# A change to a kernel

A Trainium2 kernel in raw Bass. Each change is traced through the code before it is run; then its result is given, and at the end why.

## The inputs

From the reference program:

~~~python
D_MODEL = 1024
BATCH = 1
SEQ = 128
DEPTH = 4
DEC_BATCH = 1
DEC_SEQ = 512
PAST_LEN = 128
GRID_W = 64
N_MIXERS = 3
N_HEADS = 16
N_KV_HEADS = 4
HEAD_DIM = D_MODEL // N_HEADS
Q_PER_KV = N_HEADS // N_KV_HEADS
QKV_DIM = (N_HEADS + 2 * N_KV_HEADS) * HEAD_DIM
WINDOW = 128
BLOCK = 128
ROPE_THETA = 10000.0
POOL_WINDOWS = (2, 4, 8, 16)
N_POOL_GROUPS = 4
POOL_GROUP_DIM = D_MODEL // N_POOL_GROUPS
N_FFT_GROUPS = 4
FFT_GROUP_DIM = D_MODEL // N_FFT_GROUPS
D_FF = ((8 * D_MODEL // 3 + 127) // 128) * 128
CONV_W = 3
EPS = 1e-6
NEG_INF = -1e30
N_ATTN_LAYERS = (DEPTH + 2) // 3
N_POOL_LAYERS = (DEPTH + 1) // 3
N_FFT_LAYERS = DEPTH // 3
kernel_name = 'hybrid_diffusion_prefix_trunk_step'
_drawn_inputs = setup_inputs
def setup_inputs(seed: int = 0) -> dict:
    key = jax.random.key(seed)
    ks = jax.random.split(key, 24)
    def nrm(k, shape, scale=1.0):
        return jax.random.normal(k, shape, jnp.float32) * scale
    cache_shape = (DEC_BATCH, N_ATTN_LAYERS, PAST_LEN, N_KV_HEADS, HEAD_DIM)
    return {
        'x_prompt': nrm(ks[0], (BATCH, SEQ, D_MODEL)),
        'x_sample': nrm(ks[1], (DEC_BATCH, DEC_SEQ, D_MODEL)),
        'cache_k': nrm(ks[2], cache_shape),
        'cache_v': nrm(ks[3], cache_shape),
        'c': nrm(ks[4], (DEC_BATCH, D_MODEL)),
        'c_ctx': nrm(ks[5], (D_MODEL,)),
        'norm_mix': 1.0 + nrm(ks[6], (DEPTH, D_MODEL), 0.1),
        'norm_ffn': 1.0 + nrm(ks[7], (DEPTH, D_MODEL), 0.1),
        'ada_w': nrm(ks[8], (DEPTH, D_MODEL, 6 * D_MODEL), 0.5 * D_MODEL ** -0.5),
        'ada_b': nrm(ks[9], (DEPTH, 6 * D_MODEL), 0.02),
        'attn_w_qkv': nrm(ks[10], (N_ATTN_LAYERS, D_MODEL, QKV_DIM), D_MODEL ** -0.5),
        'attn_q_norm': 1.0 + nrm(ks[11], (N_ATTN_LAYERS, HEAD_DIM), 0.1),
        'attn_k_norm': 1.0 + nrm(ks[12], (N_ATTN_LAYERS, HEAD_DIM), 0.1),
        'attn_sink': nrm(ks[13], (N_ATTN_LAYERS, N_HEADS)),
        'attn_w_o': nrm(ks[14], (N_ATTN_LAYERS, N_HEADS * HEAD_DIM, D_MODEL), (N_HEADS * HEAD_DIM) ** -0.5),
        'pool_w': nrm(ks[15], (N_POOL_LAYERS, N_POOL_GROUPS, POOL_GROUP_DIM, POOL_GROUP_DIM), POOL_GROUP_DIM ** -0.5),
        'pool_scale': 1.0 + nrm(ks[16], (N_POOL_LAYERS, D_MODEL), 0.1),
        'fnet_w': nrm(ks[17], (N_FFT_LAYERS, D_MODEL, D_MODEL), D_MODEL ** -0.5),
        'ffn_w_in': nrm(ks[18], (DEPTH, D_MODEL, 2 * D_FF), D_MODEL ** -0.5),
        'ffn_conv_w': nrm(ks[19], (DEPTH, CONV_W, 2 * D_FF), CONV_W ** -0.5),
        'ffn_conv_b': nrm(ks[20], (DEPTH, 2 * D_FF), 0.02),
        'ffn_w_out': nrm(ks[21], (DEPTH, D_FF, D_MODEL), D_FF ** -0.5),
    }
def setup_inputs(seed=0):
    import zlib
    import numpy as np
    out = dict(_drawn_inputs(seed))
    spreads = {}
    factors = {'cache_k': 3.174, 'attn_q_norm': 8.0, 'attn_sink': 8.0, 'ffn_conv_b': 5.079}
    for name, (base, spread) in spreads.items():
        noise = np.random.default_rng([zlib.crc32(name.encode()), seed]).standard_normal(out[name].shape)
        drawn = base * np.exp(spread * noise) if base else spread * noise
        out[name] = __import__('jax').numpy.asarray(drawn.astype(out[name].dtype))
    for name, factor in factors.items():
        out[name] = (out[name] * factor).astype(out[name].dtype)
    return out
~~~

## The kernel

This version passes the check below. Parts that the changes do not touch are left out, as marked.

~~~python
from contextlib import ExitStack
import numpy as np
import concourse.bass as bass
from concourse import mybir
F32 = mybir.dt.float32
F32R = mybir.dt.float32r
ALU = mybir.AluOpType
ACT = mybir.ActivationFunctionType
P = 128
D = 1024
KT = D // P
LAT, CTX = 512, 128
LAT0, CTX0 = 1, 514
NT = 642
TAIL = 256
MAIN = NT - TAIL
DEPTH = 4
KINDS = ("attn", "pool", "fnet", "attn")
HD = 64
NHEADS = 16
FCH = 258
FEVEN = FCH + CTX
ONE_BANKS = (7, 0, 1, 2, 3)
# ... lines 24 to 27 left out
AW = 256
NCH = 6 * D // AW
CT = AW // P
# ... lines 31 to 37 left out
MIX_UNITS = {"attn": 20, "pool": 0, "fnet": 8}
FFN_UNITS = 2 * (2 * HALF + KT)
FIRST_CHUNKS = 2 * D // AW
# ... lines 41 to 47 stand in the diff
DOWN_PAIRS = (8, 6)
HALF_TURNS = UP_ROWS + DOWN_PAIRS[0]
LAYER_TURNS = HALF_TURNS + UP_ROWS + DOWN_PAIRS[1]
SECOND_TILE = UP_ROWS + 2 * DOWN_PAIRS[0]
COND_COLS = 62
ROW_COLS = 32
SHIFT_AT = (0, CTX0 - 1)
SHIFTS = slice(0, CTX0, CTX0 - 1)
# ... lines 56 to 60 left out
class Chain:
    def __init__(self, eng, sem):
        self.eng, self.sem, self.n, self.off = eng, sem, 0, 0
    def link(self, ins):
        self.n += 1
        ins.then_inc(self.sem, 1)
        self.eng.wait_ge(self.sem, self.n + self.off)
# ... lines 68 to 72 left out
def build(nc, t):
    with ExitStack() as ctx:
        def sb(name, shape, dt=F32, stack=None):
            return (stack or ctx).enter_context(nc.sbuf_tensor(name, shape, dt))
        def sem(name):
            return ctx.enter_context(nc.semaphore(name))
# ... lines 79 to 84 left out
        ada_w = [sb(f"ada_w{s}", [P, KT, AW]) for s in range(2)]
# ... lines 86 to 103 left out
        ident = sb("ident", [P, P])
# ... lines 105 to 107 left out
        tail = [sb(f"tail{s}", [P, TAIL]) for s in range(2)]
        rstd = sb("rstd", [P, NT])
# ... lines 110 to 121 left out
        with ExitStack() as a:
# ... lines 123 to 125 left out
            scaled = [sb(f"scaled{s}", [P, NT], F32, a) for s in range(2)]
# ... lines 127 to 166 left out
        with ExitStack() as a:
            first_w = [sb(f"first_w{c}", [P, KT, AW], F32, a) for c in range(2, FIRST_CHUNKS)]
        stage_store = sb("stage_store", [P, 64 * 256 + 64])
        assert stage_store is not None and tmp_store is not None
        ps = ctx.enter_context(nc.psum_tensor("ps", [P, 8, 512], F32))
        INV_LAT, INV_CTX = 4, 5
        SUMS = slice(256, 266)
        ADA_APART = ps[:, 6, 0:AW], ps[:, 7, 0:CT * ROW_COLS]
        ADA_SHARED = ps[:, 7, 0:AW], ps[:, 7, AW:AW + CT * ROW_COLS]
        Q0, K0, V0 = 4, 2, 0
        const_in = sem("const_in")
        x_in = [sem(f"x_in{n}") for n in range(len(X_PARTS))]
# ... lines 179 to 184 stand in the diff
        hi_made = sem("hi_made")
        lo_made = sem("lo_made")
        unit_done = sem("unit_done")
# ... lines 188 to 190 left out
        taken = [sem(f"taken{s}") for s in range(2)]
# ... lines 192 to 214 left out
        first_in = [sem(f"first_in{c}") for c in range(2, FIRST_CHUNKS)]
# ... lines 216 to 271 left out
        def wait_taken(eng, u):
            eng.wait_ge(taken[u % 2], u // 2 + 1)
# ... lines 274 to 281 left out
        def explicit(layer, second):
            return KINDS[layer] in ("pool", "fnet") and not second
        def z_product(s):
            return ps[:].rearrange("p b n -> p (b n)")[:, (4 + 2 * s) * 512:(4 + 2 * s) * 512 + 5 * P]
        units = []
        for layer, kind in enumerate(KINDS):
# ... lines 288 to 304 left out
        TOKEN_BLOCKS = [LAT0 + P * n for n in range(LAT // P)] + [CTX0]
        KEYS = ((128, 384), (0, 384), (0, 384), (128, 384), (128, 256))
        FIRST_KEYS = (0, 0, 1, 2, 4)
        CACHED = (384, 384, 384, 0)
# ... lines 309 to 315 left out
        def down_row(s):
            return ada_w[s][:].rearrange("p k c -> p (k c)").rearrange("p (a c) -> p a c", a=2)
        def first_chunk(p):
            return (p + FIRST_PAIRS) % FIRST_CHUNKS
# ... lines 320 to 327 stand in the diff
        @block.sync
        def _(sp):
            def load_unit(u, par, k, src):
                if not isinstance(u, int) or u >= 2:
                    sp.wait_ge(lo_made, u - 1)
                sp.dma_start(w_raw[par][:, 0:k, :], src).then_inc(raw_in[par], 16)
            def load_units(u0, n):
                for u in range(u0, u0 + n):
                    k, arr, row = units[u]
                    load_unit(u, u % 2, k, arr[row].rearrange("p (k c) -> p k c", k=k))
            def load_chunk(c, par, src):
                if not isinstance(c, int) or c >= 2:
                    sp.wait_ge(ada_mm, c - 1)
                sp.dma_start(ada_w[par][:], src).then_inc(ada_in[par], 16)
# ... lines 342 to 361 left out
            load_units(0, 2)
# ... lines 363 to 367 left out
            load_first(3)
            for dst, src in CONSTS:
# ... lines 370 to 375 stand in the diff
            for layer, kind in enumerate(KINDS):
                u0 = UNIT0[layer]
                if layer and kind != "pool":
                    load_units(u0, 2)
                    sp.wait_ge(unit_done, u0)
# ... lines 381 to 384 left out
                        sp.dma_start(dst, src).then_inc(stage_in, 16)
                elif kind == "fnet":
# ... lines 387 to 393 stand in the diff
                    if kind == "attn" and n == 13:
                        sp.wait_ge(qk_ready, 10 * (a + 1))
# ... lines 396 to 398 left out
                        if layer == 0:
                            for c in range(FIRST_CHUNKS + 2, NCH):
# ... lines 401 to 404 left out
                for half in range(2):
                    ub = u0 + MIX_UNITS[kind] + half * (2 * HALF + KT)
# ... lines 407 to 411 left out
                    for n in range(2 * HALF):
                        load_units(ub + n, 1)
                        if kind == "pool" and not half and n == 1:
                            sp.wait_ge(row_used, turns_in(layer, 0) + 1)
                            sp.dma_start(ada_w[0][:], t["w_pool"]).then_inc(w_pool_in, 16)
# ... lines 417 to 420 left out
                    if more and half == 0:
                        if kind == "pool":
                            sp.wait_ge(pool_done, KT)
                        if layer == 0:
                            sp.wait_ge(ada_mm, NCH)
# ... lines 426 to 434 left out
        def _(pool):
# ... lines 436 to 445 left out
            pool.memset(rstd[:], 1.0).then_inc(setup_done, 1)
            pool.memset(h[:, :, :, SHIFTS].rearrange("p k t c -> p (k t) c").bitcast(F32), 0.0).then_inc(setup_done, 1)
            for layer in range(DEPTH):
                for second in (False, True):
                    m = 2 * layer + second
                    for kk in range(1, KT):
# ... lines 452 to 456 left out
                        else:
                            pool.tensor_tensor(sq_sum[:], sq_sum[:], sq[kk % 2][:], ALU.add).then_inc(sq_added, 1)
                    if KINDS[layer] == "attn" and not second:
# ... lines 460 to 464 left out
                        for w in range(w0, w0 + 40):
# ... lines 466 to 473 left out
                            pool.tensor_tensor(prob[w % 3][:, :, end:end + 1].rearrange("p h c -> p (h c)"),
                                               sink[:, a, head:head + 5:4], q_rms[:, tile, nb, :],
                                               ALU.mult).then_inc(sink_put, 1)
        @block.tensor
        def _(pe):
            def products(par, kk, b, first, last, plain=False):
                main, wide = ps[:, 2 * par, 0:MAIN], ps[:, 2 * par + 1, :]
                wh, wl = w_hi[par][:, kk, :], w_lo[par][:, kk, :]
                if plain:
                    for n, (w, part) in enumerate(((wh, 0), (wh, 1), (wl, 0))):
                        pe.matmul(main, w, b[:, part, 0:MAIN], start=(first and n == 0), stop=(last and n == 2))
                        mm = pe.matmul(wide[:, 0:TAIL], w, b[:, part, MAIN:NT], start=(first and n == 0),
                                       stop=(last and n == 2))
                    return mm
                pe.matmul(main, wh, b[:, 0, 0:MAIN], start=first, stop=False)
                pe.matmul(main, wh, b[:, 1, 0:MAIN], start=False, stop=False)
                pe.matmul(wide, wh, b[:, :, MAIN:NT], start=first, stop=last, skip_group_check=True)
                pe.matmul(main, wl, b[:, 0, 0:MAIN], start=False, stop=last)
                return pe.matmul(wide[:, 0:TAIL], wl, b[:, 0, MAIN:NT], start=False, stop=last,
                                 skip_group_check=True)
            def unit(u, par, k, rhs, ready=None, prior=None, middle=None, at=None, frees=False, plain=False):
                pe.wait_ge(lo_made, u + 1)
                if prior is None or not isinstance(prior, int) or prior > 0:
                    pe.wait_ge(taken[par], prior)
                for kk in range(k):
# ... lines 499 to 502 left out
                    mm = products(par, kk, rhs(kk), kk == 0, kk == k - 1, plain)
                    if frees and kk < k - 1:
                        mm.then_inc(h_free, 1)
                mm.then_inc(unit_done, 1)
            def first_units(u, layer, second):
# ... lines 508 to 511 left out
                unit(u, 0, KT, h_tiles, made, u // 2, lambda: sum_squares(layer, second), 6)
                if KINDS[layer] == "pool":
                    pe.wait_ge(pool_taken, KT)
                unit(u + 1, 1, KT, h_tiles, None, u // 2, lambda: turn_back(rms_base(layer, second)), 3)
            def h_tiles(kk):
                return h[:, kk, :, :]
            def f_tiles(kk):
                return f[:, kk, :, :]
            def first_tile(s, kk):
# ... lines 521 to 537 stand in the diff
            def block_sums(src, sel, cols, first=True, last=True):
                for tb in range(5):
                    at = TOKEN_BLOCKS[tb]
                    c0 = SUMS.start + 2 * tb
                    mm = pe.matmul(ps[:, INV_CTX, c0:c0 + cols], src[:, at:at + P], sel,
                                   start=first and (last or tb == 0), stop=last, skip_group_check=first != last)
                return mm
            def turn_back(r, cols=1):
                pe.wait_ge(inv_made, r + 1)
                for tb in range(5):
                    out = ps[:, INV_LAT, tb * P:(tb + 1) * P] if tb < 4 else ps[:, INV_CTX, 0:P]
# ... lines 549 to 557 stand in the diff
                pe.wait_ge(sq_added, (KT - 1) * (m + 1) - lone)
                if m:
# ... lines 560 to 566 left out
                keep_warm(4, ps[:, 7, 3 * P:4 * P])
                pe.wait_ge(sq_added, (KT - 1) * (m + 1))
                block_sums(sq[(KT - 1) % 2], ones[:], 1, first=False).then_inc(sum_done, 1)
                keep_warm(3, ps[:, 7, 3 * P:4 * P])
# ... lines 571 to 581 left out
            def chunk_turn(c):
                return c // 2 if c < 2 else c // 2 - (FIRST_CHUNKS - 2) // 2
            def ada_multiply(batch, b, par, turn, out=ADA_APART):
                if 2 <= batch < FIRST_BATCHES:
                    weights = first_w[batch + b - 2]
                    pe.wait_ge(first_in[batch + b - 2], 16)
                else:
                    weights = ada_w[par]
                    pe.wait_ge(ada_in[par], turn * 16 + 16)
                first = isinstance(b, int) and b == 0
                if first and batch:
                    pe.wait_ge(ada_row, batch)
                    pe.wait_ge(ada_done, batch)
                for r in range(2):
                    for j in range(4):
                        mm = pe.matmul(out[0][32 * j:32 * j + 32, :],
                                       cond_act[:, 4 * r + j, bass.ds(b * 2, ROW_COLS)],
                                       weights[:, 4 * r + j, :], start=(first and r == 0), stop=(r == 1),
                                       skip_group_check=True)
                mm.then_inc(ada_mm, 1)
            def ada_turn(batch, out=ADA_APART):
                pe.wait_ge(ada_row, batch + 1)
                for n in range(CT):
                    mm = pe.matmul(out[1][:, n * ROW_COLS:(n + 1) * ROW_COLS], ada_rows[:, n * P:(n + 1) * P],
                                   pick[:], start=True, stop=True)
                mm.then_inc(ada_col, 1)
            pe.wait_ge(setup_done, N_SETUP)
# ... lines 609 to 634 stand in the diff
            pe.wait_ge(shift_put, 1)
            for layer, kind in enumerate(KINDS):
                u0 = UNIT0[layer]
                if explicit(layer, False):
                    sum_squares(layer, False)
                    turn_back(rms_base(layer, False))
                    keep_warm(IDLE_TILES[kind], ps[:, 7, 3 * P:4 * P])
                if kind == "attn":
                    a = layer // 3
                    if layer:
                        first_units(u0, layer, False)
                    for n in range(2, 12):
                        unit(u0 + n, n % 2, KT, h_tiles, None, (u0 + n) // 2,
# ... lines 648 to 650 left out
                        if n in (5, 8):
# ... lines 652 to 655 left out
                            for tb in range(5):
                                at = TOKEN_BLOCKS[tb]
                                mm = pe.transpose(ps[:, 6 + tb // 4, (tb % 4) * P:(tb % 4 + 1) * P],
                                                  qkv[:, V0 + v, at:at + P], ident[:])
                            mm.then_inc(v_turned, 1)
# ... lines 661 to 663 left out
                    def scores(w):
# ... lines 665 to 668 left out
                        if w - w0 < 2:
                            wait_taken(pe, u0 + 10 + w - w0)
                        pe.wait_ge(qk_ready, 10 * a + tile + 3)
                        for hd in range(2):
# ... lines 673 to 677 left out
                            mm = pe.matmul(out[:, lo:hi], q, qkv[rows, K0 + ga, first:first + hi - lo],
                                           start=True, stop=True)
                            if nb < 4:
                                mm = pe.matmul(out[:, CACHED[nb]:CACHED[nb] + P], q, ck[rows, ga, :],
                                               start=True, stop=True)
                            mm.then_inc(s_done, 1)
                    def turn(w):
                        nb, _ = WORK[w - w0]
                        for hd in range(2):
# ... lines 687 to 691 left out
                            for b in BLOCKS[nb]:
                                mm = pe.transpose(ps[:, 4 + hd, b * P:(b + 1) * P],
                                                  prob[w % 3][:, hd, b * P:(b + 1) * P], ident[:])
                            mm.then_inc(t_done, 1)
                    def values(w):
# ... lines 697 to 701 left out
                        for b in BLOCKS[nb]:
                            for hd in range(2):
                                kv = slice(HD * (2 * ga + hd), HD * (2 * ga + hd + 1))
                                own = KEYS[nb][0] <= b * P < KEYS[nb][1]
                                v = v_tok[:, FIRST_KEYS[nb] + b - KEYS[nb][0] // P, kv] if own else cv[:, kv]
                                mm = pe.matmul(out_bank(layer, w)[HD * hd:HD * hd + HD, :], v,
                                               probT[w % 3][hd][:, b * P:(b + 1) * P],
                                               start=(b == BLOCKS[nb][0]), stop=(b == BLOCKS[nb][-1]))
                        mm.then_inc(o_done, 1)
                    def first_output(kk):
                        if kk == 0:
                            pe.wait_ge(lo_made, u0 + 13)
                            pe.wait_ge(max_made, w0 + 39)
                        pe.wait_ge(ol_made, w0 + 4 * KT + kk + 1)
                        mm = products(0, kk, h_tiles(kk), kk == 0, kk == KT - 1)
                        if kk == KT - 1:
                            mm.then_inc(unit_done, 1)
                    scores(w0)
# ... lines 720 to 739 stand in the diff
                    for n in range(13, 20):
                        unit(u0 + n, n % 2, KT, h_tiles, None, (u0 + n) // 2, frees=(n == 19),
                             plain=(n == 19))
                elif kind == "pool":
                    def group_product(n):
# ... lines 745 to 750 left out
                        for tb in range(5):
                            at = TOKEN_BLOCKS[tb]
                            for kk in range(2):
                                mm = pe.matmul(ps[:, 4 + 2 * par + tb // 4, (tb % 4) * P:(tb % 4 + 1) * P],
                                               h_whole[:, 2 * g + kk, at:at + P], ada_w[0][:, n, kk * P:(kk + 1) * P],
                                               start=(kk == 0), stop=(kk == 1))
                        mm.then_inc(z_done, 1)
                    def pooling(n):
# ... lines 759 to 761 left out
                        if n < 2:
                            wait_taken(pe, u0 - 2 + n)
                        else:
                            pe.wait_ge(pool_taken, n - 1)
                        for tb in range(5):
                            t0, t1 = POOL_SPAN[tb] if tb < 4 else (0, CTX)
                            mm = pe.matmul(ps[:, 2 * par + tb // 4, t0:t1], z[par][:, tb * P:(tb + 1) * P],
                                           pool_tab[:, g, POOL_AT[tb]:POOL_AT[tb] + t1 - t0],
                                           start=(tb in (0, 4)), stop=(tb in (3, 4)), skip_group_check=True)
                        mm.then_inc(pool_done, 1)
# ... lines 772 to 776 left out
                else:
                    def stage_one(g):
                        pe.wait_ge(hl_made, low_base(layer, False) + 2 * g + 2)
                        for tb in range(5):
# ... lines 781 to 785 left out
                            for kk in range(2):
                                for n, (hx, tab) in enumerate(((h_hi, tab_hi), (h_hi, tab_lo), (h_lo, tab_hi))):
                                    mm = pe.matmul(ps[:, ONE_BANKS[tb], 0:FCH], hx[:, 2 * g + kk, at:at + P],
                                                   tab[:, kk, :], start=(kk == 0 and n == 0),
                                                   stop=(kk == 1 and n == 2))
                            mm.then_inc(one_done, 1)
                    def stage_two(g):
# ... lines 793 to 799 left out
                        for bank, col, rows, first, part in ((P_BANK, 0, P, 2, 0), (Q_BANK, P, P, 6, P),
# ... lines 801 to 803 left out
                            for tb in range(4):
                                for n, (ab, tab) in enumerate(((ab_hi[s], tab_hi), (ab_hi[s], tab_lo),
                                                               (ab_lo[s], tab_hi))):
                                    mm = pe.matmul(ps[0:rows, bank, 0:FCH], ab[:, tb, col:col + rows],
                                                   tab[:, first + tb, :], start=(tb == 0 and n == 0),
                                                   stop=(tb == 3 and n == 2), skip_group_check=True)
                            mm.then_inc(two_done, 1)
# ... lines 811 to 851 left out
        def _(act):
            def split_hi(u, par, k, turn):
                if not isinstance(u, int) or u >= 2:
                    act.wait_ge(unit_done, u - 1)
                act.wait_ge(raw_in[par], turn * 16 + 16)
                act.activation(w_hi[par][:, 0:k, :], w_raw[par][:, 0:k, :], ACT.Copy).then_inc(hi_made, 1)
            def tail_copy(u, par):
                act.wait_ge(unit_done, u + 1)
                act.activation(tail[par][:], ps[:, 2 * par + 1, TAIL:2 * TAIL], ACT.Copy).then_inc(tail_copied, 1)
# ... lines 861 to 863 left out
            def split_next(u, plain=False):
                if plain:
                    no_tail(u)
                else:
                    tail_copy(u, u % 2)
                if u + 2 < len(units):
                    split_hi(u + 2, u % 2, units[u + 2][0], (u + 2) // 2)
# ... lines 871 to 905 left out
            def gained(layer, second, tiles):
                m = 2 * layer + second
                shift = 24 if second else 0
                for kk in tiles:
# ... lines 910 to 912 left out
                    elif kk == 0:
                        act.wait_ge(gain_made, m + FIRST_PAIRS)
                    if second and KINDS[layer] != "pool":
                        if kk < KT - 1:
                            act.wait_ge(h_free, HFREE0[layer] + kk + 1)
                        else:
                            act.wait_ge(unit_done, UNIT0[layer] + MIX_UNITS[KINDS[layer]])
# ... lines 920 to 925 left out
            def norm(layer, second, first=0):
                m = 2 * layer + second
                if not explicit(layer, second):
                    gained(layer, second, range(first, KT))
                if m:
                    root(rms_base(layer, second), sum_done, m + 1, 1.0 / D, 1)
# ... lines 932 to 945 left out
            act.wait_ge(setup_done, N_SETUP)
            act.activation(cond_act[:], cond_act[:], ACT.Silu).then_inc(cond_made, 1)
# ... lines 948 to 963 stand in the diff
            act.wait_ge(shift_low, 1)
            act.activation(h[:, :, :, SHIFTS].rearrange("p k t c -> p (k t) c"),
# ... lines 966 to 968 left out
            for layer, kind in enumerate(KINDS):
                u0 = UNIT0[layer]
                norm(layer, False, KT if layer == 0 else 0 if explicit(layer, False) else KT - 1)
                if kind == "attn":
                    a = layer // 3
                    for n in range(12):
                        i = n - K0
                        if i in (1, 2):
# ... lines 977 to 984 stand in the diff
                            act.wait_ge(sq_added, (KT - 1) * (2 * layer + 1))
                        for at, nn, cnd in JOINED:
                            src, bias = scaled[n % 2][:, at:at + nn], scaled[n % 2][:, SHIFT_AT[cnd]:SHIFT_AT[cnd] + 1]
# ... lines 988 to 1167 left out
        def _(dve):
            own = Chain(dve, dve_own)
            def split_lo(u, par, k):
                dve.wait_ge(hi_made, u + 1)
                dve.tensor_tensor(w_lo[par][:, 0:k, :], w_raw[par][:, 0:k, :], w_hi[par][:, 0:k, :].bitcast(F32),
                                  ALU.subtract).then_inc(lo_made, 1)
            def split_next(u):
                if u + 2 < len(units):
                    split_lo(u + 2, u % 2, units[u + 2][0])
            def ada_copy(batch, end, out=ADA_APART):
                dve.wait_ge(ada_mm, end)
                if batch:
                    dve.wait_ge(ada_col, batch)
                dve.tensor_copy(ada_rows[:], out[0]).then_inc(ada_row, 1)
# ... lines 1182 to 1222 left out
            def invert(r, cols):
                dve.wait_ge(rms_made, r + 1)
                if r:
                    dve.wait_ge(inv_turned, r)
                if cols == 1:
                    dve.reciprocal(inv_rms[:, :, 0:1], rms[:, :, 0:1]).then_inc(inv_made, 1)
                    return
                own.link(dve.reciprocal(inv_rms[:, :, 0:cols], rms[:, :, 0:cols]))
                dve.tensor_copy(inv_wide[:].rearrange("p b (c n) -> p b c n", c=cols),
                                inv_rms[:, :, 0:cols].unsqueeze(3).broadcast_to((P, 5, cols, P // cols))
                                ).then_inc(inv_made, 1)
# ... lines 1234 to 1245 left out
            def first_mods(j):
                dve.wait_ge(ada_col, j + 1)
                cols = ADA_APART[1].rearrange("p (n b c) -> p b n c", n=CT, c=2)[:, 0, :, :]
                now = slice(CT * j, CT * j + CT)
                tiles = slice(KT + CT * j, KT + CT * j + CT)
                dve.tensor_tensor(mods[0][:, tiles, :], cols, ada_bias[:, 0, tiles, :], ALU.add).then_inc(ada_done, 1)
                dve.wait_ge(ada_done, j + 1)
                dve.scalar_tensor_tensor(gain_now[:, now, :], mods[0][:, KT + CT * j:KT + CT * j + CT, :], 1.0,
                                         gains[:, 0, 0, now, :], ALU.add, ALU.mult).then_inc(gain_made, 1)
                dve.wait_ge(gain_made, j + 1)
            def gained_low(layer, second, tiles):
                m = 2 * layer + second
                shift = 24 if second else 0
                for kk in tiles:
                    dve.wait_ge(hh_made, KT * m + kk + 1)
                    if m:
                        dve.tensor_tensor(h_lo[:, kk, SHIFTS], mods[layer % 2][:, shift + kk, :],
                                          h_hi[:, kk, SHIFTS].bitcast(F32), ALU.subtract)
                    for at, n, cnd in STREAMS:
                        op = dve.scalar_tensor_tensor(h_lo[:, kk, at:at + n], x[:, kk, at:at + n],
                                                      gain_now[:, kk, cnd:cnd + 1],
                                                      h_hi[:, kk, at:at + n].bitcast(F32),
                                                      ALU.mult, ALU.subtract)
                    op.then_inc(hl_made, 1)
# ... lines 1270 to 1274 left out
            def norm(layer, second, first=0):
                m = 2 * layer + second
                r = rms_base(layer, second)
                if first == 0:
                    gain(layer, second)
                if not explicit(layer, second):
                    gained_low(layer, second, range(first, KT))
                if m:
                    invert(r, 1)
                if KINDS[layer] == "fnet" and not second:
                    split_tables(range(4))
                dve.wait_ge(inv_turned, r + 1)
                dve.tensor_copy(rstd[:, LAT0:LAT0 + LAT], ps[:, INV_LAT, :])
                dve.tensor_copy(rstd[:, CTX0:CTX0 + CTX], ps[:, INV_CTX, 0:CTX]).then_inc(rstd_made, 1)
                dve.wait_ge(rstd_made, m + 1)
# ... lines 1290 to 1301 left out
            def normed_tiles(layer, tiles):
# ... lines 1303 to 1316 left out
                for kk in tiles:
                    dve.wait_ge(hh_made, base + kk + 1)
                    dve.wait_ge(xn_made, KT * (layer - 1) + kk + 1)
                    for at, n, cnd in STREAMS:
                        op = dve.scalar_tensor_tensor(h_lo[:, kk, at:at + n], xn[kk % 2][:, at:at + n],
                                                      md[:, kk, cnd:cnd + 1],
                                                      h_hi[:, kk, at:at + n].bitcast(F32), ALU.add, ALU.subtract)
                    op.then_inc(hl_made, 1)
            def add_tails(u, par):
                dve.wait_ge(tail_copied, u + 1)
                dve.tensor_tensor(tail[par][:], ps[:, 2 * par + 1, 0:TAIL], tail[par][:],
                                  ALU.add).then_inc(tail_added, 1)
                dve.wait_ge(tail_added, u + 1)
            def rescale(u, par):
# ... lines 1331 to 1343 stand in the diff
                for at, n, src, cnd in ((LAT0, MAIN - LAT0, ps[:, 2 * par, LAT0:MAIN], 0),
                                        (MAIN, LAT0 + LAT - MAIN, end[:, 0:LAT0 + LAT - MAIN], 0),
                                        (CTX0, CTX, end[:, CTX0 - MAIN:NT - MAIN], 1)):
                    if at == MAIN:
# ... lines 1348 to 1351 left out
                    if isinstance(o, int):
                        xt, gt = x[:, o, at:at + n], gate[:, o, cnd:cnd + 1]
                    else:
                        xt = x[:, bass.ds(o, 1), at:at + n].rearrange("p a n -> p (a n)")
                        gt = gate[:, bass.ds(o, 1), cnd]
# ... lines 1357 to 1372 stand in the diff
            dve.tensor_tensor(first_shift[:, :, 1, :], mods[0][:, 0:KT, :], first_shift[:, :, 0, :].bitcast(F32),
                              ALU.subtract).then_inc(shift_low, 1)
            dve.wait_ge(const_in, 16 * len(CONSTS))
# ... lines 1376 to 1382 stand in the diff
                if kind == "fnet":
                    split_tables(range(4, 10))
                gate = pool_gate if kind == "pool" else mods[layer % 2][:, 16:16 + KT, :]
                if kind == "attn":
# ... lines 1387 to 1401 left out
                    def turn_pairs(lat):
# ... lines 1403 to 1405 left out
                        dve.tensor_tensor(lat, lat, swapped[:], ALU.add).then_inc(qk_ready, 1)
                    def query_tables():
                        dve.wait_ge(qk_ready, 10 * a + 2)
                        dve.tensor_scalar(rope_cos[:], rope_cos[:], head_gain[:, a, 0:1], None, ALU.mult)
                        dve.tensor_scalar(rope_sin[:], rope_sin[:], head_gain[:, a, 2:3], None,
                                          ALU.mult).then_inc(rope_made, 1)
                        dve.wait_ge(rope_made, a + 1)
                    def query(tile):
# ... lines 1414 to 1420 left out
                        dve.tensor_scalar(neg_scale[:, tile, :, :], q_scale[:, tile, :, :], -1.0, None,
                                          ALU.mult).then_inc(q_scaled, 1)
                        turn_pairs(qkv[:, n, LAT0:LAT0 + LAT])
                    for n in range(12):
                        if n >= 2:
                            dve.wait_ge(qkv_out, 12 * a + n - 1)
                        if n in (3, 4):
                            invert(r0 + n - 3, 2)
                        if n in (6, 9):
                            v = (n - 6) // 3
                            dve.wait_ge(v_turned, 2 * a + v + 1)
# ... lines 1432 to 1438 stand in the diff
                        if n == 4:
                            query_tables()
                        if n > 4:
# ... lines 1442 to 1462 left out
                    def normed(w):
# ... lines 1464 to 1468 left out
                        for hd in range(2):
                            dve.tensor_scalar(prob[w % 3][:, hd, lo:hi], prob[w % 3][:, hd, lo:hi],
                                              st[:, hd, 5:6], None, ALU.mult).then_inc(p_ready, 1)
                    def out_lo(w):
                        nb, tile = WORK[w - w0]
                        cols = slice(TOKEN_BLOCKS[nb], TOKEN_BLOCKS[nb] + P)
                        dve.wait_ge(oh_made, w + 1)
                        dve.tensor_tensor(h_lo[:, tile, cols], out_bank(layer, w),
                                          h_hi[:, tile, cols].bitcast(F32), ALU.subtract).then_inc(ol_made, 1)
                    for w in range(w0, w0 + 44):
# ... lines 1479 to 1481 left out
                            query(KT - 1)
                        if 1 <= w - w0 <= 40:
# ... lines 1484 to 1492 stand in the diff
                    mixed(u0 + 12, layer, gate)
                else:
                    if kind == "fnet":
# ... lines 1496 to 1503 left out
                        def folded_low(g):
# ... lines 1505 to 1510 left out
                            dve.tensor_tensor(total[:], even_sb[:], ps[:, Q_BANK, 0:FEVEN],
                                              ALU.add).then_inc(folded_made, 1)
# ... lines 1513 to 1551 left out
                def convolved(par, v, pair):
# ... lines 1553 to 1557 left out
                    dve.scalar_tensor_tensor(conv_out[par][:], u_pad[par][:, 2:NT + 2], cw(2), conv_out[par][:],
                                             ALU.mult, ALU.add).then_inc(conv_done, 1)
                    if par == 1:
# ... lines 1561 to 1563 left out
                        dve.tensor_tensor(prod[:], gate_act[:], conv_out[1][:], ALU.mult).then_inc(prod_made, 1)
# ... lines 1565 to 1700 left out
    cols = np.concatenate([np.arange(D + 256, D + 512), np.arange(D, D + 256), qcols])
# ... lines 1702 to 1749 left out
~~~

## The check

Each version is built for the chip and then run in the instruction-level simulator with its race detector on. The run must end, and the outputs must be finite and agree with the reference within bounds. A version can fail by a data race, a semaphore race, a deadlock, NaN or inf, wrong values, a read of memory that it has not written, or a refusal by the build. The simulator fills memory that was never written with NaN and refuses most reads of bytes that still belong to an earlier tile.

## Change 1, to the kernel above

~~~diff
--- before.py
+++ after.py
@@ -41,7 +41,6 @@
 FIRST_PAIRS = FIRST_CHUNKS // 2
 FIRST_BATCHES = FIRST_PAIRS + 1
 X_PARTS = ((0, 2), (2, 4), (4, 8))
-SHIFT_OUT = slice(MAIN, MAIN + 4)
 FIRST_OUTPUT = {39: (0, 1, 2), 40: (3, 4), 41: (5,), 42: (6, 7)}
 IDLE_TILES = {"pool": 17, "fnet": 23}
 UP_ROWS = 10
@@ -179,6 +178,8 @@
         shift_high = sem("shift_high")
         shift_low = sem("shift_low")
         shift_put = sem("shift_put")
+        shift_done = sem("shift_done")
+        shift_added = sem("shift_added")
         conv_in = sem("conv_in")
         stage_in = sem("stage_in")
         raw_in = [sem(f"raw_in{s}") for s in range(2)]
@@ -320,8 +321,10 @@
         def x_part(kk):
             return next(n for n, (_, end) in enumerate(X_PARTS) if kk < end)
         def chunk_of_work(layer, w):
-            c = FIRST_CHUNKS + w // 2 - 1
-            return c if layer == 0 and w % 2 == 0 and FIRST_CHUNKS <= c < NCH else None
+            c = FIRST_CHUNKS + (w if w < 2 else w // 2)
+            return c if layer == 0 and (w < 2 or w % 2 == 0 and w >= 4) and c < NCH else None
+        def shift_bank(s):
+            return ps[:, 6 + s, 0:4]
         def out_bank(layer, w):
             return ps[:, 6 + (w % 2 if layer else 0), 0:P]
         block = ctx.enter_context(nc.Block())
@@ -370,6 +373,7 @@
                 sp.dma_start(dst[:], t[src]).then_inc(const_in, 16)
             for p in range(4, FIRST_CHUNKS):
                 load_first(p)
+            load_units(2, 2)
             sp.dma_start(conv[:], t["conv"]).then_inc(conv_in, 16)
             sp.dma_start(cond_wide[:], t["cond_wide"]).then_inc(wide_in, 16)
             sp.wait_ge(ada_mm, FIRST_CHUNKS)
@@ -387,7 +391,7 @@
                     sp.dma_start(tab_raw[:, 0:2, :], t["dft"][8:10].rearrange("k p c -> p k c")).then_inc(tab_in[1], 16)
                     sp.dma_start(ctx_tab[:], t["dft_ctx"]).then_inc(ctx_tab_in, 16)
                 for n in range(MIX_UNITS[kind]):
-                    if n >= 2:
+                    if n >= (2 if layer else 4):
                         load_units(u0 + n, 1)
                     if layer == 0 and n in (2, 3):
                         load_chunk(FIRST_CHUNKS + n - 2, n % 2, chunk_rows(FIRST_CHUNKS + n - 2))
@@ -521,17 +525,19 @@
                 if kk == 0:
                     pe.wait_ge(lo_made, s + 1)
                 pe.wait_ge(hl_made, kk + 1)
-                products(s, kk, h_tiles(kk), kk == 0, kk == KT - 1)
+                mm = products(s, kk, h_tiles(kk), kk == 0, kk == KT - 1)
+                if kk == KT - 1:
+                    mm.then_inc(unit_done, 1)
             def shift_products(s):
                 if s == 0:
                     pe.wait_ge(shift_low, 1)
-                out = ps[:, 2 * s, SHIFT_OUT]
+                out = shift_bank(s)
                 for kk in range(KT):
                     pe.matmul(out, w_hi[s][:, kk, :], first_shift[:, kk, :, :], start=(kk == 0), stop=(kk == KT - 1),
                               skip_group_check=True)
                     mm = pe.matmul(out[:, 0:2], w_lo[s][:, kk, :], first_shift[:, kk, 0, :], start=False,
                                    stop=(kk == KT - 1), skip_group_check=True)
-                mm.then_inc(unit_done, 1)
+                mm.then_inc(shift_done, 1)
             def first_tiles(kk):
                 for s in range(2):
                     first_tile(s, kk)
@@ -549,9 +555,10 @@
                     src = inv_rms[:, tb, 0:1].broadcast_to((P, P)) if cols == 1 else inv_wide[:, tb, :]
                     mm = pe.transpose(out, src, ident[:])
                 mm.then_inc(inv_turned, 1)
-            def keep_warm(n, out):
+            def keep_warm(n, out, tile=None):
+                tile = ident[:] if tile is None else tile
                 for _ in range(n):
-                    pe.matmul(out, ident[:], ident[:], start=True, stop=True)
+                    pe.matmul(out, tile, tile, start=True, stop=True)
             def sum_squares(layer, second):
                 m = 2 * layer + second
                 lone = explicit(layer, second)
@@ -609,26 +616,23 @@
             pe.wait_ge(cond_made, 1)
             pe.wait_ge(cond_in, 16 * len(COND_CONSTS))
             ada_multiply(0, 0, 0, 0)
+            keep_warm(1, ps[:, INV_LAT, 0:P], ada_w[0][:, 0, 0:P])
             ada_turn(0)
-            first_tiles(0)
-            ada_multiply(1, 0, 1, 0)
-            first_tiles(1)
-            ada_turn(1)
-            ada_multiply(2, 0, 0, 0)
-            first_tiles(2)
-            ada_turn(2)
-            first_tiles(3)
-            ada_multiply(3, 0, 0, 0)
-            first_tiles(4)
-            ada_turn(3)
-            first_tiles(5)
-            first_tiles(6)
-            first_tiles(7)
+            keep_warm(7, ps[:, INV_LAT, 0:P], ada_w[0][:, 0, 0:P])
+            for j in range(1, FIRST_PAIRS):
+                ada_multiply(j, 0, j % 2, 0)
+                first_tiles(CT * j - 2)
+                ada_turn(j)
+                first_tiles(CT * j - 1)
+            ada_multiply(FIRST_PAIRS, 0, 0, 0)
+            first_tiles(KT - 2)
             sum_squares(0, False)
-            for b in range(FIRST_PAIRS):
-                ada_multiply(FIRST_PAIRS, b, 0, 0)
+            ada_multiply(FIRST_PAIRS, 1, 0, 0)
+            first_tiles(KT - 1)
             pe.wait_ge(const_in, 16 * len(CONSTS))
             turn_back(0)
+            ada_multiply(FIRST_PAIRS, 2, 0, 0)
+            ada_multiply(FIRST_PAIRS, 3, 0, 0)
             ada_turn(FIRST_PAIRS)
             for s in range(2):
                 shift_products(s)
@@ -720,20 +724,22 @@
                     for w in range(w0, w0 + 43):
                         if w + 1 < w0 + 40:
                             scores(w + 1)
+                        c = chunk_of_work(layer, w)
                         if w == w0:
                             keep_warm(3, ps[:, 7, 3 * P:4 * P])
                             sum_heads(layer, 9)
-                            keep_warm(8, ps[:, 7, 3 * P:4 * P])
+                            keep_warm(8 if c is None else 3, ps[:, 6, 3 * P:4 * P])
                         if w == w0 + 1:
-                            keep_warm(14, ps[:, 7, 3 * P:4 * P])
+                            keep_warm(14 if c is None else 8, ps[:, 6, 3 * P:4 * P])
+                        if c is not None and w - w0 < 2:
+                            ada_multiply(FIRST_BATCHES, c - FIRST_CHUNKS, c % 2, chunk_turn(c), ADA_SHARED)
                         if w - w0 >= 3:
                             values(w - 3)
                         if 1 <= w - w0 <= 40:
                             turn(w - 1)
-                        c = chunk_of_work(layer, w)
-                        if c is not None:
+                        if c is not None and w - w0 >= 2:
                             ada_multiply(FIRST_BATCHES, c - FIRST_CHUNKS, c % 2, chunk_turn(c), ADA_SHARED)
-                        if layer == 0 and w == 36:
+                        if layer == 0 and w == 34:
                             ada_turn(FIRST_BATCHES, ADA_SHARED)
                         for kk in FIRST_OUTPUT.get(w - w0, ()):
                             first_output(kk)
@@ -948,16 +954,18 @@
             for u in range(2):
                 split_hi(u, u, units[u][0], 0)
             gained(0, False, (0, 1))
-            for kk in range(2):
+            for kk in range(4):
                 square_tile(0, False, kk)
             gained(0, False, (2, 3))
-            for kk in range(2, 4):
+            for kk in range(4, 6):
                 square_tile(0, False, kk)
             gained(0, False, (4, 5))
-            for kk in range(4, KT):
+            for kk in range(6, KT):
                 square_tile(0, False, kk)
             gained(0, False, (6, 7))
             root(0, sum_done, 1, 1.0 / D, 1)
+            for u in range(2):
+                tail_copy(u, u)
             act.wait_ge(ada_done, FIRST_BATCHES)
             act.activation(first_shift[:, :, 0, :], mods[0][:, 0:KT, :], ACT.Copy).then_inc(shift_high, 1)
             act.wait_ge(unit_done, 2)
@@ -977,8 +985,14 @@
                             root(RMS0[layer] + i, heads_summed, 10 * a + i, 1.0 / HD, 2)
                         elif i > 2:
                             query_root(a, i - 3)
-                        split_next(u0 + n)
+                        if u0 + n < 2:
+                            act.wait_ge(shift_done, u0 + n + 1)
+                            split_hi(u0 + n + 2, n, KT, 1)
+                        else:
+                            split_next(u0 + n)
                         wait_taken(act, u0 + n)
+                        if u0 + n < 2:
+                            act.wait_ge(shift_added, u0 + n + 1)
                         if i >= 2:
                             act.wait_ge(heads_summed, 10 * a + i - 1)
                         elif i >= 0 and layer:
@@ -1331,13 +1345,14 @@
                 dve.wait_ge(unit_done, u + 1)
                 dve.tensor_tensor(scaled[par][:, 0:MAIN], ps[:, 2 * par, 0:MAIN], rstd[:, 0:MAIN], ALU.mult)
                 add_tails(u, par)
-                op = dve.tensor_tensor(scaled[par][:, MAIN:NT], tail[par][:], rstd[:, MAIN:NT], ALU.mult)
-                if isinstance(u, int) and u < 2:
-                    own.link(op)
-                    shifts, cols = ps[:, 2 * par, SHIFT_OUT], scaled[par][:, SHIFTS]
-                    own.link(dve.tensor_copy(cols, shifts[:, 0:2]))
-                    op = dve.tensor_tensor(cols, shifts[:, 2:4], cols, ALU.add)
-                op.then_inc(taken[par], 1)
+                dve.tensor_tensor(scaled[par][:, MAIN:NT], tail[par][:], rstd[:, MAIN:NT],
+                                  ALU.mult).then_inc(taken[par], 1)
+            def add_shift(u):
+                wait_taken(dve, u)
+                dve.wait_ge(shift_done, u + 1)
+                own.link(dve.tensor_copy(scaled[u][:, SHIFTS], shift_bank(u)[:, 0:2]))
+                dve.tensor_tensor(scaled[u][:, SHIFTS], shift_bank(u)[:, 2:4], scaled[u][:, SHIFTS],
+                                  ALU.add).then_inc(shift_added, 1)
             def update(u, par, o, gate, plain=False):
                 dve.wait_ge(unit_done, u + 1)
                 end = ps[:, 2 * par + 1, 0:TAIL] if plain else tail[par][:]
@@ -1357,16 +1372,22 @@
                     op = dve.scalar_tensor_tensor(xt, src, gt, xt, ALU.mult, ALU.add)
                 op.then_inc(taken[par], 1)
             dve.wait_ge(cond_in, 16 * len(COND_CONSTS))
+            ada_copy(0, 1)
+            split_lo(0, 0, KT)
+            first_mods(0)
+            split_lo(1, 1, KT)
             for j in range(FIRST_PAIRS):
-                ada_copy(j, j + 1)
-                first_mods(j)
-                if j == 0:
-                    for u in range(2):
-                        split_lo(u, u, units[u][0])
                 dve.wait_ge(x_in[x_part(CT * j)], 16)
-                gained_low(0, False, range(CT * j, CT * j + CT))
+                gained_low(0, False, (CT * j,))
+                if j + 1 < FIRST_PAIRS:
+                    ada_copy(j + 1, j + 2)
+                gained_low(0, False, (CT * j + 1,))
+                if j + 1 < FIRST_PAIRS:
+                    first_mods(j + 1)
+            invert(0, 1)
+            norm(0, False, KT)
+            rescale(0, 0)
             ada_copy(FIRST_PAIRS, FIRST_CHUNKS)
-            invert(0, 1)
             ada_add(FIRST_PAIRS, 0, 0, FIRST_PAIRS)
             dve.wait_ge(ada_done, FIRST_BATCHES)
             dve.wait_ge(shift_high, 1)
@@ -1376,7 +1397,8 @@
             own.link(dve.tensor_scalar(neg_sink[:], sink[:], -1.0, None, ALU.mult))
             for layer, kind in enumerate(KINDS):
                 u0 = UNIT0[layer]
-                norm(layer, False, KT if layer == 0 else 0 if explicit(layer, False) else KT - 1)
+                if layer:
+                    norm(layer, False, 0 if explicit(layer, False) else KT - 1)
                 if kind in ("pool", "fnet"):
                     normed_tiles(layer, (0, 1))
                     normed_tiles(layer, (2, 3))
@@ -1432,7 +1454,11 @@
                             dve.tensor_copy(v_tok[:, 0:4, v * P:(v + 1) * P],
                                             ps[:, 6, :].rearrange("p (b c) -> p b c", b=4))
                             dve.tensor_copy(v_tok[:, 4, v * P:(v + 1) * P], ps[:, 7, 0:P]).then_inc(v_ready, 1)
-                        rescale(u0 + n, n % 2)
+                        if u0 + n:
+                            rescale(u0 + n, n % 2)
+                        if u0 + n == 1:
+                            add_shift(0)
+                            add_shift(1)
                         split_next(u0 + n)
                         if n in (3, 4):
                             rotate(n - 3)
@@ -1484,9 +1510,9 @@
                             normed(w - 1)
                         if w - w0 >= 4:
                             out_lo(w - 4)
+                        if layer == 0 and w == 33:
+                            ada_copy(FIRST_BATCHES, NCH, ADA_SHARED)
                         if layer == 0 and w == 35:
-                            ada_copy(FIRST_BATCHES, NCH, ADA_SHARED)
-                        if layer == 0 and w == 37:
                             ada_add(FIRST_BATCHES, 0, FIRST_CHUNKS, NCH - FIRST_CHUNKS, ADA_SHARED)
                     if layer == 0:
                         dve.wait_ge(ada_done, FIRST_BATCHES + 1)
~~~

### Trace

1. Hunks in order.
- `SHIFT_OUT` goes; semaphores `shift_done`, `shift_added` appear.
- `chunk_of_work` is remapped; `shift_bank(s)` is bank 6+s, columns 0:4.
- SP: `load_units(2, 2)` moves early, and layer 0's loop starts at n=4.
- PE: `first_tile` raises `unit_done`; `shift_products` raises `shift_done`; `keep_warm` takes a tile; the prologue becomes a loop, with multiplies (4,2) and (4,3) after `turn_back(0)`.
- PE work loop: chunks at w=0,1; warm-up partly in bank 6; `ada_turn` at 34.
- ACT: squares earlier, tail copies of units 0,1 earlier, waits on `shift_done` and `shift_added`.
- DVE: `add_shift` is split from `rescale`; the prologue is interleaved; `norm(0)` and `rescale(0, 0)` precede `ada_copy(FIRST_PAIRS, FIRST_CHUNKS)`; late copy and add move to 33 and 35.

2. Does the prologue loop cover everything? FIRST_CHUNKS=8, FIRST_PAIRS=4, CT=2. j=1 does tiles 0,1; j=2 does 2,3; j=3 does 4,5; then 6 and 7. Multiplies: batches 0 to 3 with b=0, then batch 4 with b=0..3, so `ada_mm` ends at 8. Batches 2, 3 and 4 read `first_w[0]`, `[1]` and `[2..5]`. All are covered.

3. Can PE and DVE wait on each other there? Multiply j=1 needs `ada_row` 1 and `ada_done` 1, from `ada_copy(0,1)` and `first_mods(0)`; the latter needs `ada_col` 1 from `ada_turn(0)`. Tile 0 needs `hl_made` 1; DVE makes tile 0, then copies batch 1 (`ada_mm` 2, already issued), so `ada_turn(1)` is met, then tile 1. Middle, j=2: `ada_done` 2 comes from `first_mods(1)` after `ada_col` 2. Last: multiply (4,0) needs `ada_row` 4 and `ada_done` 4, supplied during DVE's j=2 trip. `sum_squares(0)` depends on ACT squares and the pool, and ACT's squares of tiles 4 to 7 stand behind waits for `gain_made` 2 and 3, from `first_mods(1)` and `first_mods(2)`, whose `ada_turn(1)` and `ada_turn(2)` are earlier on PE. No cycle.

4. Warm-up on `ada_w[0]`: chunk 0 has arrived, since `ada_multiply(0,...)` waits `ada_in[0]`. Reloading requires `ada_mm` at least 7, later on the same PE queue. Bank 4 has no other reader then, and `turn_back` starts its own groups. Sound.

5. Do shift banks collide? Bank 6 was last read by `ada_copy(4,8)`; PE passed `ada_row` 5 in `ada_turn(4)`. Bank 7 is read by `ada_add`; DVE waits `ada_done` 5 before `shift_low`, and PE waits `shift_low`. DVE reads bank s only after `shift_done` s+1. For bank 7 reuse at n=5, unit 5 needs `taken[1]` at 2, from `rescale(3)`, behind DVE's wait for `qkv_out` 2, which ACT gives after `shift_added` 2. The chain closes.

6. Are `scaled` columns 0 and 513 read early? ACT waits `taken` and `shift_added` n+1. `add_shift` waits `taken` for u, links its copy, and then adds. `rescale(2)` waits `qkv_out` 1. Closed.

7. Weight buffers: `w_hi[n]` is rewritten by ACT after `shift_done` n+1; `w_lo[n]` follows through `hi_made`. SP's `load_unit(2)` waits `lo_made` 1 and unit 3 waits 2; inputs and CONSTS that those need are queued ahead. `raw_in` reaches 32, matching turn 1. `unit_done` 2 guards ACT's write of h shift columns; shift products read `first_shift`, not h. Closed.

8. Work loop: w=0,1 give chunks 8,9; w=4,6,...,30 give 10..23; NCH=24, so 16 chunks once each. Does a start clear the open group in bank 7? The bank-7 warm-up at w=0 precedes the b=0 multiply, and later warm-ups use bank 6, first overwritten by `values` at w=3; layer 0's `out_bank` stays at 6. `ada_copy` at 33 needs `ada_mm` 24, issued at w=30; `ada_turn` at 34 follows `turn(33)`, hence DVE's trip 34. The lag of one turn between copy, turn and add is kept.

9. Reordered DVE prologue. Which waits did `rescale(0, 0)` lose? Formerly `ada_copy(FIRST_PAIRS, FIRST_CHUNKS)`, with `dve.wait_ge(ada_mm, end)` at 8, stood before it. Now before its first write it has passed `inv_turned` 1 and `unit_done` 1. PE issues multiplies (4,2) and (4,3) after `turn_back(0)`, so neither wait covers them.

10. Does that matter for memory? `scaled` is allocated in `with ExitStack() as a`, and that stack closes. `first_w` is allocated in a later `with ExitStack() as a`, and also closes; `stage_store` then holds the space. So `scaled` and `first_w` are aliases in the scoped region. Multiplies (4,2) and (4,3) read `first_w[4]` and `[5]`. Each is 8·256·4 = 8192 bytes, so they lie at 32768..49151 from their base.

11. Where is `scaled[0]`? It takes 642·4 = 2568 bytes. The tiles before it are on lines 123 to 125, left out. `qkv` has 12 tiles of 642 columns, 30816 bytes; if it is among them at the same base, `scaled[0]` starts at or beyond 30816 and reaches at least 33384, inside `first_w[4]`. Only a prefix of at most 30200 bytes or of at least 49152 would avoid the two chunks. SP's `sp.wait_ge(ada_mm, FIRST_CHUNKS)` before the layer loop agrees with the attention buffers overlaying `first_w`. The address itself is not printed.

12. Is there another order? `rescale` waits for `tail_copied` only after its main write, and ACT's `tail_copy` does not wait for the multiplies. The Trainium skill's overview says that engines run in parallel and synchronize only through semaphores, so DVE's write and PE's weight reads would overlap.

13. PSUM for the early rescale: DVE reads banks 0, 1, 4, 5 while PE writes 6, and ACT reads 1 before DVE does or 3 apart. No bank collision under the PSUM rule.

14. Semaphore counts and banks close. The remaining exposure is the write of `scaled[0]` against reads of the last `first_w` chunks, unordered since `ada_mm` 8 now comes afterwards. Its overlap depends on hidden offsets, but the likely layout makes it real, so the forecast is a data race found by the detector, ahead of any damage to values.

Verdict before the run: it fails with a data race (chance of passing: 40 in 100).

### Result

The version passed the check. It also gave the right result on a Trainium2 chip.

## Why change 1 passed

A near version failed with a data race:

~~~text
RaceCondition: Single-core race (core 0)
WRITE(w_lo0) without proper synchronization with prior op READ(w_lo0) which is PE instruction #174, but this WRITE is only synchronized with PE instructions through #172.
Prior Instruction I-1596 :  PE Matmult out=[dt.float32@ps_set+3072:[[4096, 128], [1, 2]]] in=[dt.float32r@first_shift_set:[[32, 128], [1, 2]], dt.float32r@w_lo0_set:[[1408, 128], [1, 128]]] start_tensor_calc=False stop_tensor_calc=False tile_size=(128, 128) tile_position=(0, 0) 
[cut]
~~~

From that version to this one:

~~~diff
--- before.py
+++ after.py
@@ -966,5 +966,5 @@
             root(0, sum_done, 1, 1.0 / D, 1)
             for u in range(2):
-                split_next(u)
+                tail_copy(u, u)
             act.wait_ge(ada_done, FIRST_BATCHES)
             act.activation(first_shift[:, :, 0, :], mods[0][:, 0:KT, :], ACT.Copy).then_inc(shift_high, 1)
@@ -986,5 +986,8 @@
                         elif i > 2:
                             query_root(a, i - 3)
-                        if layer or n >= 2:
+                        if u0 + n < 2:
+                            act.wait_ge(shift_done, u0 + n + 1)
+                            split_hi(u0 + n + 2, n, KT, 1)
+                        else:
                             split_next(u0 + n)
                         wait_taken(act, u0 + n)
@@ -1454,8 +1457,8 @@
                         if u0 + n:
                             rescale(u0 + n, n % 2)
-                        split_next(u0 + n)
                         if u0 + n == 1:
                             add_shift(0)
                             add_shift(1)
+                        split_next(u0 + n)
                         if n in (3, 4):
                             rotate(n - 3)
~~~

The easiest place to break was the reuse of the first two weight buffers. Before the change, `shift_products` raised `unit_done` on its last matmul, so `split_hi`'s `act.wait_ge(unit_done, u - 1)` covered the shift products too. Now `first_tile` raises it, and the shift products read `w_hi[s]` and `w_lo[s]` afterwards.

The near version's message shows the gap. `ps_set+3072` is bank 6 (6 × 512), and two columns read with `w_lo0` are `out[:, 0:2]` in `shift_products(0)`. There ACT ran `split_next(u)` in the prologue, so `hi_made` for unit 2 rested on `unit_done` 1 only. DVE's `split_lo` waits only for that `hi_made`, so its write of `w_lo0` was unordered with PE #174. `w_hi[0]` had another fault, which the message does not name: ACT ran `split_hi` for unit 2 before it raised `shift_high`, and PE's shift products wait for `shift_low`, which DVE raises after `shift_high`, so they would have read unit 2's weights there, in order but wrong.

This version has only `tail_copy(u, u)` in the prologue, then `act.wait_ge(shift_done, u0 + n + 1)` before `split_hi(u0 + n + 2, n, KT, 1)`. `hi_made` 3 and 4 therefore imply `shift_done` 1 and 2, and `split_lo` inherits that; at n = 1 `add_shift` now precedes `split_next` on DVE, because ACT raises `hi_made` 4 only after its wait for `shift_added` 1; in the old order DVE and ACT would wait on each other. The deciding rule, that a write must be ordered after earlier reads on another engine, comes from the message and from the overview's statement that engines synchronize only through semaphores. The chip also gave the right result.

The trace in hindsight. Steps 10, 11 and 14 went wrong. Step 11 said "if it is among them at the same base, `scaled[0]` starts at or beyond 30816" and step 14 made that "the likely layout". Two closed `ExitStack`s show that space may be shared, not that these two byte ranges meet. The missing order that steps 9 and 12 found is real: `inv_turned` 1 and `unit_done` 1 both precede multiplies (4,2) and (4,3). An overlap would therefore be a race, and the detector reported none, so the ranges are likely disjoint. About 18 KiB more before `scaled[0]` (49152 − 30816 = 18336 bytes) would place it past `first_w[5]`. With no printed overlap, the forecast should have rested on the printed waits, which close for the buffers and banks whose sharing is printed.

Step 7 did reach the real risk: "`w_hi[n]` is rewritten by ACT after `shift_done` n+1; `w_lo[n]` follows through `hi_made`". It did not say that `unit_done` no longer covers the shift products, and step 14 gave it no place. Step 8 left out that `ada_turn` itself waits `ada_row` 6 for batch 5, which also orders it, directly, after `ada_copy` at w=33.

To carry over. When a semaphore's increment moves to an earlier instruction, list the later reads it used to cover and find the new wait ahead of every overwrite of those buffers, including writers that wait only at second hand. Shared allocation scope alone does not show that two byte ranges overlap.
